# Seeding of loop semaphores with initial credits and trimming of repeated waits in the GLA head loop and the MLA row-sum spill

A Trainium2 kernel in raw Bass, reviewed for correctness before it was run.

## The reference

~~~python
import math
import jax
import jax.numpy as jnp
from jax import lax
import numpy as np
D_MODEL = 1024
BATCH = 1
SEQ = 1024
DEPTH = 2
CHUNK = 64
Q_BLOCK = 128
N_MIXERS = 3
EPS = 1e-6
NEG_INF = -1e30
D_FF = 4 * D_MODEL
N_MOD = 6
GLA_HEADS = 4
GLA_DK = D_MODEL // (2 * GLA_HEADS)
GLA_DV = D_MODEL // GLA_HEADS
GLA_GATE_RANK = 16
GLA_GATE_TEMP = 16.0
GLA_KW = GLA_HEADS * GLA_DK
GLA_VW = GLA_HEADS * GLA_DV
GLA_IN = 2 * GLA_KW + 2 * GLA_VW + GLA_GATE_RANK
GLA_SPLITS = [GLA_KW, 2 * GLA_KW, 2 * GLA_KW + GLA_VW, 2 * GLA_KW + 2 * GLA_VW]
MLA_HEADS = 16
MLA_NOPE = 64
MLA_ROPE = 32
MLA_V = 64
MLA_Q_RANK = 384
MLA_KV_RANK = 256
MLA_IN = MLA_Q_RANK + MLA_KV_RANK + MLA_ROPE
ROPE_THETA = 10000.0
GDN_K_HEADS = 8
GDN_V_HEADS = 16
GDN_DK = 128
GDN_DV = 128
GDN_CONV = 4
GDN_QKW = GDN_K_HEADS * GDN_DK
GDN_VW = GDN_V_HEADS * GDN_DV
GDN_CONV_W = 2 * GDN_QKW + GDN_VW
GDN_IN = GDN_CONV_W + GDN_VW + 2 * GDN_V_HEADS
GDN_SPLITS = [GDN_CONV_W, GDN_CONV_W + GDN_VW, GDN_CONV_W + GDN_VW + GDN_V_HEADS]
N_GLA = len(range(0, DEPTH, N_MIXERS))
N_MLA = len(range(1, DEPTH, N_MIXERS))
N_GDN = len(range(2, DEPTH, N_MIXERS))
kernel_name = "chunk_causal_hybrid_gla_mla_gdn_trunk"
def rms_norm(x, g):
    xf = x.astype(jnp.float32)
    y = xf * lax.rsqrt(jnp.mean(xf * xf, axis=-1, keepdims=True) + EPS)
    return (y * g.astype(jnp.float32)).astype(x.dtype)
def l2_normalize(x):
    return x * lax.rsqrt(jnp.sum(x * x, axis=-1, keepdims=True) + EPS)
def to_chunks(t, heads):
    b, s = t.shape[0], t.shape[1]
    return t.reshape(b, s // CHUNK, CHUNK, heads, -1).transpose(1, 0, 3, 2, 4)
def from_chunks(t):
    nc, b, h, l, d = t.shape
    return t.transpose(1, 0, 3, 2, 4).reshape(b, nc * l, h, d)
def gla_mixer(h, w_in, w_gate_up, b_gate, head_g, w_out):
    b, s, _ = h.shape
    f32 = jnp.float32
    q, k, v, r, g_lr = jnp.split(h @ w_in, GLA_SPLITS, axis=-1)
    log_a = jax.nn.log_sigmoid((g_lr @ w_gate_up + b_gate).astype(f32)) / GLA_GATE_TEMP
    qc = to_chunks(q.astype(f32) * GLA_DK ** -0.5, GLA_HEADS)
    kc = to_chunks(k.astype(f32), GLA_HEADS)
    vc = to_chunks(v.astype(f32), GLA_HEADS)
    cum = jnp.cumsum(to_chunks(log_a, GLA_HEADS), axis=3)
    k_end = kc * jnp.exp(cum[..., -1:, :] - cum)
    dec = jnp.exp(cum[..., -1, :])
    def step(state, inp):
        d, ke, vv, qq = inp
        state = d[..., :, None] * state + jnp.einsum('bhlk,bhlv->bhkv', ke, vv)
        return state, jnp.einsum('bhlk,bhkv->bhlv', qq, state)
    s0 = jnp.zeros((b, GLA_HEADS, GLA_DK, GLA_DV), f32)
    _, o = lax.scan(step, s0, (dec, k_end, vc, qc))
    o = rms_norm(from_chunks(o), head_g) * jax.nn.silu(r.astype(f32)).reshape(b, s, GLA_HEADS, GLA_DV)
    return o.reshape(b, s, GLA_VW).astype(h.dtype) @ w_out
def rope_tables(positions):
    half = MLA_ROPE // 2
    inv_freq = ROPE_THETA ** (-jnp.arange(half, dtype=jnp.float32) / half)
    ang = positions.astype(jnp.float32)[..., None] * inv_freq
    return jnp.cos(ang), jnp.sin(ang)
def apply_rope(x, cos, sin):
    x1, x2 = jnp.split(x.astype(jnp.float32), 2, axis=-1)
    return jnp.concatenate([x1 * cos - x2 * sin, x1 * sin + x2 * cos], axis=-1).astype(x.dtype)
def mla_mixer(h, positions, w_in, q_norm_g, w_uq, kv_norm_g, w_ukv, w_out):
    b, s, _ = h.shape
    c_q, c_kv, k_rope = jnp.split(h @ w_in, [MLA_Q_RANK, MLA_Q_RANK + MLA_KV_RANK], axis=-1)
    q = (rms_norm(c_q, q_norm_g) @ w_uq).reshape(b, s, MLA_HEADS, MLA_NOPE + MLA_ROPE)
    kv = (rms_norm(c_kv, kv_norm_g) @ w_ukv).reshape(b, s, MLA_HEADS, MLA_NOPE + MLA_V)
    q_nope, q_rope = jnp.split(q, [MLA_NOPE], axis=-1)
    k_nope, v = jnp.split(kv, [MLA_NOPE], axis=-1)
    cos, sin = rope_tables(positions)
    q_rope = apply_rope(q_rope, cos[:, :, None, :], sin[:, :, None, :])
    k_rope = apply_rope(k_rope, cos, sin)
    scale = (MLA_NOPE + MLA_ROPE) ** -0.5
    n_blk = s // Q_BLOCK
    key_chunk = jnp.arange(s) // CHUNK
    def blocks(t):
        return t.reshape(b, n_blk, Q_BLOCK, MLA_HEADS, -1).transpose(1, 0, 2, 3, 4)
    def attend(args):
        qn, qr, blk = args
        sc = (jnp.einsum('bqhd,bkhd->bhqk', qn, k_nope)
              + jnp.einsum('bqhr,bkr->bhqk', qr, k_rope)).astype(jnp.float32) * scale
        q_chunk = (blk * Q_BLOCK + jnp.arange(Q_BLOCK)) // CHUNK
        mask = key_chunk[None, :] <= q_chunk[:, None]
        p = jax.nn.softmax(jnp.where(mask, sc, NEG_INF), axis=-1).astype(v.dtype)
        return jnp.einsum('bhqk,bkhd->bqhd', p, v)
    o = lax.map(attend, (blocks(q_nope), blocks(q_rope), jnp.arange(n_blk)))
    o = o.transpose(1, 0, 2, 3, 4).reshape(b, s, MLA_HEADS * MLA_V)
    return o @ w_out
def causal_conv(x, w):
    s = x.shape[1]
    xp = jnp.pad(x, ((0, 0), (GDN_CONV - 1, 0), (0, 0)))
    out = xp[:, 0:s] * w[0]
    for j in range(1, GDN_CONV):
        out = out + xp[:, j:j + s] * w[j]
    return out
def gdn_mixer(h, w_in, conv_w, a_log, dt_bias, norm_g, w_out):
    b, s, _ = h.shape
    f32 = jnp.float32
    qkv, z, b_raw, a_raw = jnp.split(h @ w_in, GDN_SPLITS, axis=-1)
    qkv = jax.nn.silu(causal_conv(qkv, conv_w))
    q, k, v = jnp.split(qkv.astype(f32), [GDN_QKW, 2 * GDN_QKW], axis=-1)
    rep = GDN_V_HEADS // GDN_K_HEADS
    q = jnp.repeat(l2_normalize(q.reshape(b, s, GDN_K_HEADS, GDN_DK)), rep, axis=2) * GDN_DK ** -0.5
    k = jnp.repeat(l2_normalize(k.reshape(b, s, GDN_K_HEADS, GDN_DK)), rep, axis=2)
    beta = jax.nn.sigmoid(b_raw.astype(f32))
    g = -jnp.exp(a_log.astype(f32)) * jax.nn.softplus(a_raw.astype(f32) + dt_bias.astype(f32))
    qc = to_chunks(q.reshape(b, s, -1), GDN_V_HEADS)
    kc = to_chunks(k.reshape(b, s, -1), GDN_V_HEADS)
    vc = to_chunks(v, GDN_V_HEADS)
    bc = to_chunks(beta, GDN_V_HEADS)[..., 0]
    cum = jnp.cumsum(to_chunks(g, GDN_V_HEADS)[..., 0], axis=-1)
    strict = jnp.tril(jnp.ones((CHUNK, CHUNK), dtype=bool), -1)
    diff = jnp.where(strict, cum[..., :, None] - cum[..., None, :], 0.0)
    kk = jnp.einsum('nbhik,nbhjk->nbhij', kc, kc)
    a_mat = jnp.where(strict, bc[..., :, None] * jnp.exp(diff) * kk, 0.0)
    lhs = a_mat + jnp.eye(CHUNK, dtype=f32)
    rhs = jnp.concatenate([bc[..., None] * vc, (bc * jnp.exp(cum))[..., None] * kc], axis=-1)
    sol = lax.linalg.triangular_solve(lhs, rhs, left_side=True, lower=True, unit_diagonal=True)
    w_v, w_k = jnp.split(sol, [GDN_DV], axis=-1)
    k_end = kc * jnp.exp(cum[..., -1:] - cum)[..., None]
    dec = jnp.exp(cum[..., -1])
    def step(state, inp):
        wv, wk, ke, d, qq = inp
        u = wv - jnp.einsum('bhlk,bhkv->bhlv', wk, state)
        state = d[..., None, None] * state + jnp.einsum('bhlk,bhlv->bhkv', ke, u)
        return state, jnp.einsum('bhlk,bhkv->bhlv', qq, state)
    s0 = jnp.zeros((b, GDN_V_HEADS, GDN_DK, GDN_DV), f32)
    _, o = lax.scan(step, s0, (w_v, w_k, k_end, dec, qc))
    o = rms_norm(from_chunks(o), norm_g) * jax.nn.silu(z.astype(f32)).reshape(b, s, GDN_V_HEADS, GDN_DV)
    return o.reshape(b, s, GDN_VW).astype(h.dtype) @ w_out
def squared_relu_mlp(h, w_up, w_down):
    return jnp.square(jax.nn.relu(h @ w_up)) @ w_down
def setup_inputs(seed: int = 0) -> dict:
    key = jax.random.key(seed)
    ks = iter(jax.random.split(key, 40))
    f32 = jnp.float32
    def nrm(shape, scale):
        return jax.random.normal(next(ks), shape, f32) * scale
    def gain(shape):
        return 1.0 + nrm(shape, 0.1)
    x = nrm((BATCH, SEQ, D_MODEL), 1.0)
    c = nrm((BATCH, D_MODEL), 1.0)
    positions = jnp.broadcast_to(jnp.arange(SEQ, dtype=jnp.int32), (BATCH, SEQ))
    ada_w = nrm((DEPTH, D_MODEL, N_MOD * D_MODEL), 0.5 * D_MODEL ** -0.5)
    ada_b = nrm((DEPTH, N_MOD * D_MODEL), 0.01)
    norm_pre_g = gain((DEPTH, 2, D_MODEL))
    norm_post_g = gain((DEPTH, 2, D_MODEL))
    gla_w_in = nrm((N_GLA, D_MODEL, GLA_IN), D_MODEL ** -0.5)
    gla_w_gate_up = nrm((N_GLA, GLA_GATE_RANK, GLA_KW), GLA_GATE_RANK ** -0.5)
    gla_b_gate = nrm((N_GLA, GLA_KW), 0.1)
    gla_head_g = gain((N_GLA, GLA_DV))
    gla_w_out = nrm((N_GLA, GLA_VW, D_MODEL), GLA_VW ** -0.5)
    mla_w_in = nrm((N_MLA, D_MODEL, MLA_IN), D_MODEL ** -0.5)
    mla_q_norm_g = gain((N_MLA, MLA_Q_RANK))
    mla_w_uq = nrm((N_MLA, MLA_Q_RANK, MLA_HEADS * (MLA_NOPE + MLA_ROPE)), MLA_Q_RANK ** -0.5)
    mla_kv_norm_g = gain((N_MLA, MLA_KV_RANK))
    mla_w_ukv = nrm((N_MLA, MLA_KV_RANK, MLA_HEADS * (MLA_NOPE + MLA_V)), MLA_KV_RANK ** -0.5)
    mla_w_out = nrm((N_MLA, MLA_HEADS * MLA_V, D_MODEL), (MLA_HEADS * MLA_V) ** -0.5)
    gdn_w_in = nrm((N_GDN, D_MODEL, GDN_IN), D_MODEL ** -0.5)
    gdn_conv_w = nrm((N_GDN, GDN_CONV, GDN_CONV_W), GDN_CONV ** -0.5)
    gdn_a_log = jnp.log(jax.random.uniform(next(ks), (N_GDN, GDN_V_HEADS), f32, 1.0, 16.0))
    dt = jnp.exp(jax.random.uniform(next(ks), (N_GDN, GDN_V_HEADS), f32, math.log(1e-3), math.log(1e-1)))
    gdn_dt_bias = dt + jnp.log(-jnp.expm1(-dt))
    gdn_norm_g = gain((N_GDN, GDN_DV))
    gdn_w_out = nrm((N_GDN, GDN_VW, D_MODEL), GDN_VW ** -0.5)
    mlp_w_up = nrm((DEPTH, D_MODEL, D_FF), D_MODEL ** -0.5)
    mlp_w_down = nrm((DEPTH, D_FF, D_MODEL), D_FF ** -0.5)
    return {
        "x": x, "c": c, "positions": positions,
        "ada_w": ada_w, "ada_b": ada_b, "norm_pre_g": norm_pre_g, "norm_post_g": norm_post_g,
        "gla_w_in": gla_w_in, "gla_w_gate_up": gla_w_gate_up, "gla_b_gate": gla_b_gate,
        "gla_head_g": gla_head_g, "gla_w_out": gla_w_out,
        "mla_w_in": mla_w_in, "mla_q_norm_g": mla_q_norm_g, "mla_w_uq": mla_w_uq,
        "mla_kv_norm_g": mla_kv_norm_g, "mla_w_ukv": mla_w_ukv, "mla_w_out": mla_w_out,
        "gdn_w_in": gdn_w_in, "gdn_conv_w": gdn_conv_w, "gdn_a_log": gdn_a_log,
        "gdn_dt_bias": gdn_dt_bias, "gdn_norm_g": gdn_norm_g, "gdn_w_out": gdn_w_out,
        "mlp_w_up": mlp_w_up, "mlp_w_down": mlp_w_down,
    }
def reference(x, c, positions, ada_w, ada_b, norm_pre_g, norm_post_g,
              gla_w_in, gla_w_gate_up, gla_b_gate, gla_head_g, gla_w_out,
              mla_w_in, mla_q_norm_g, mla_w_uq, mla_kv_norm_g, mla_w_ukv, mla_w_out,
              gdn_w_in, gdn_conv_w, gdn_a_log, gdn_dt_bias, gdn_norm_g, gdn_w_out,
              mlp_w_up, mlp_w_down):
    cond = jax.nn.silu(c)
    for layer in range(DEPTH):
        mod = cond @ ada_w[layer] + ada_b[layer]
        sh_m, sc_m, gt_m, sh_f, sc_f, gt_f = [m[:, None, :] for m in jnp.split(mod, N_MOD, axis=-1)]
        h = rms_norm(x, norm_pre_g[layer, 0]) * (1.0 + sc_m) + sh_m
        kind, j = layer % N_MIXERS, layer // N_MIXERS
        if kind == 0:
            y = gla_mixer(h, gla_w_in[j], gla_w_gate_up[j], gla_b_gate[j], gla_head_g[j], gla_w_out[j])
        elif kind == 1:
            y = mla_mixer(h, positions, mla_w_in[j], mla_q_norm_g[j], mla_w_uq[j],
                          mla_kv_norm_g[j], mla_w_ukv[j], mla_w_out[j])
        else:
            y = gdn_mixer(h, gdn_w_in[j], gdn_conv_w[j], gdn_a_log[j], gdn_dt_bias[j],
                          gdn_norm_g[j], gdn_w_out[j])
        x = x + gt_m * rms_norm(y, norm_post_g[layer, 0])
        h = rms_norm(x, norm_pre_g[layer, 1]) * (1.0 + sc_f) + sh_f
        y = squared_relu_mlp(h, mlp_w_up[layer], mlp_w_down[layer])
        x = x + gt_f * rms_norm(y, norm_post_g[layer, 1])
    return x
_drawn_inputs = setup_inputs
def setup_inputs(seed=0):
    import zlib
    import numpy as np
    out = dict(_drawn_inputs(seed))
    spreads = {}
    factors = {'gla_b_gate': 4.079, 'mla_q_norm_g': 6.639}
    for name, (base, spread) in spreads.items():
        noise = np.random.default_rng([zlib.crc32(name.encode()), seed]).standard_normal(out[name].shape)
        drawn = base * np.exp(spread * noise) if base else spread * noise
        out[name] = jnp.asarray(drawn.astype(out[name].dtype))
    for name, factor in factors.items():
        out[name] = (out[name] * factor).astype(out[name].dtype)
    return out
~~~

## The kernel before

This version passed the check below.

Parts that the change does not touch are left out, as marked.

~~~python
from contextlib import ExitStack
import concourse.bass as bass
from concourse import mybir
F32 = mybir.dt.float32
F32R = mybir.dt.float32r
I32 = mybir.dt.int32
ACT = mybir.ActivationFunctionType
ALU = mybir.AluOpType
AX = mybir.AxisListType.X
ds = bass.ds
P = 128
D = 1024
S = 1024
DEPTH = 2
HALF = 512
KT = D // P
CHUNK = 64
EPS = 1e-6
GLA_HEADS, GLA_DK, GLA_DV, GLA_RANK, GLA_TEMP = 4, 128, 256, 16, 16.0
NCH = S // CHUNK
MLA_HEADS, NOPE, ROPE, MLA_V, Q_RANK, KV_RANK = 16, 64, 32, 64, 384, 256
QT, KVT = Q_RANK // P, KV_RANK // P
THETA = 10000.0
D_FF = 4 * D
FB = 256
NFB = D_FF // FB
GLA_PER_HEAD = 6
U_GLR = 0
U_GLA = 1
U_GLA_OUT = U_GLA + GLA_PER_HEAD * GLA_HEADS
U_MLP0 = U_GLA_OUT + KT
MLP_UNITS = 2 * D * D_FF // (P * 1024)
U_MLA_IN = U_MLP0 + MLP_UNITS
MLA_IN_UNITS = QT + KVT + 1
U_MLA = U_MLA_IN + MLA_IN_UNITS
U_MLA_OUT = U_MLA + MLA_HEADS
U_MLP1 = U_MLA_OUT + KT
UNITS = U_MLP1 + MLP_UNITS
N_ADA = DEPTH * 6 * KT
C_PRE = N_ADA
C_POST = C_PRE + 2 * DEPTH * KT
C_BGATE = C_POST + 2 * DEPTH * KT
C_HEADG = C_BGATE + GLA_HEADS
C_QG = C_HEADG + GLA_DV // P
C_KVG = C_QG + QT
C_FREQ = C_KVG + KVT
C_SIGN = C_FREQ + 1
NCOL = C_SIGN + 1
ADA_FIRST = 2 * KT
PI = 3.1415925
TWO_PI = (6.28125, 1.9350051879882812e-03, 3.019916050561733e-07)
ROUND = 1.5 * 2.0 ** 23
# ... lines 53 to 68 left out
def build(nc, x_in, units, ada, cols, cond_in, gate_up, pos_in, x_mid, sums_dram, out):
    ctx = ExitStack()
    AC = V = None
    with ctx:
        def sem(name):
            return ctx.enter_context(nc.semaphore(name))
        base = (nc.sbuf_base + 31) // 32 * 32
        KB = 1024
        def at(name, off, shape, dt=F32):
            return nc.alloc_sbuf_tensor_at(name, shape, dt, offset=base + off)
        X, WR, A, H, Y, T, M = 0, 32 * KB, 56 * KB, 120 * KB, 152 * KB, 184 * KB, 192 * KB
        C = 204 * KB
# ... lines 81 to 136 left out
        sums = at("sums", T, [P, S])
        sums_all = at("sums_all", T + 4 * KB, [MLA_HEADS, S])
        k_hi = [at(f"k_hi{j}", A + (8 * j) * KB, [P, S], F32R) for j in range(2)]
        k_lo = [at(f"k_lo{j}", A + (8 * j + 4) * KB, [P, S], F32R) for j in range(2)]
# ... lines 141 to 153 left out
        c_sq = [at(f"c_sq{j}", H + (52 + 2 * j) * KB, [P, HALF]) for j in range(4)]
        select = at("select", H + 40 * KB, [MLA_HEADS, S])
        recip = at("recip", H + 44 * KB, [MLA_HEADS, S])
        psum = ctx.enter_context(nc.psum_tensor("psum", [P, 8, HALF], F32))
        def ps(bank, c0=0, c1=HALF, r0=0, r1=P):
# ... lines 159 to 165 left out
        def blk(k):
            return slice(k * P, (k + 1) * P)
        def wait(eng, s, n):
            if not isinstance(n, int) or n > 0:
                eng.wait_ge(s, n)
# ... lines 171 to 185 left out
        class Norm:
            def __init__(self, name):
                self.squared = sem(f"{name}_squared")
                self.summed = sem(f"{name}_summed")
                self.rstd = sem(f"{name}_rstd")
        class Pre:
            def __init__(self, name):
# ... lines 193 to 195 left out
        NX = [Norm(f"norm_x{n}") for n in range(4)]
        NY = [Norm(f"norm_y{n}") for n in range(4)]
        PRE = [Pre(f"pre{n}") for n in range(4)]
# ... lines 199 to 201 left out
        ITEMS = [(half, k) for half in range(2) for k in range(KT)]
# ... lines 203 to 205 left out
        def act_w(act, j, u):
            if not isinstance(u, int) or u < UNITS:
                wait(act, unit_done, u - 1)
                act.wait_ge(w_loaded[j], (u - j) * 8 + 16)
                act.activation(w_hi[j][:], w_raw[j][:], ACT.Copy).then_inc(hi_ready, 1)
# ... lines 211 to 230 left out
        def act_squares(act, nm, src, items, ring):
            for n, (half, k) in enumerate(items):
                wait(act, nm.summed, n - len(ring) + 1)
                act.activation(ring[n % len(ring)][:], src[:, k, hs(half)], ACT.Square).then_inc(nm.squared, 1)
        def act_rstd(act, nm, half, bank, dst, width, seen):
            act.wait_ge(nm.summed, seen)
            AC.link(act.activation(dst[:, hs(half)], ps(bank), ACT.Ln, bias=eps[:], scale=1.0 / width))
            act.activation(dst[:, hs(half)], dst[:, hs(half)], ACT.Exp, scale=-0.5).then_inc(nm.rstd, 1)
        def pe_sums(pe, nm, items, ring, bank, first, last):
            for n, (half, k) in enumerate(items):
# ... lines 241 to 249 left out
        def act_bridge(act, n, post, pre):
# ... lines 251 to 255 left out
            if pre:
                m = pre - 1
                for idx, (half, k) in enumerate(ITEMS):
                    if post:
                        act.wait_ge(x_new[n], idx + 1)
                    wait(act, NX[m].summed, idx - 3)
                    act.activation(sq[idx % 4][:], x[:, k, hs(half)], ACT.Square).then_inc(NX[m].squared, 1)
                for half in range(2):
# ... lines 264 to 267 left out
        def dve_bridge(dve, n, post, pre):
            if post:
# ... lines 270 to 272 left out
                for idx, (half, k) in enumerate(ITEMS):
                    if k == 0:
                        dve.wait_ge(NY[n].rstd, half + 1)
                    V.link(dve.scalar_tensor_tensor(out=nt[idx % 2][:], in0=y[:, k, hs(half)],
                                                    scalar=mod[:, gate + k:gate + k + 1],
# ... lines 278 to 280 left out
            if pre:
                m = pre - 1
                shift, scale, _ = sub(m)
                for idx, (half, k) in enumerate(ITEMS):
                    if k == 0:
                        dve.wait_ge(NX[m].rstd, half + 1)
                    wait(dve, PRE[m].lo, idx - 3)
                    V.link(dve.scalar_tensor_tensor(out=nv[idx % 4][:], in0=x[:, k, hs(half)],
                                                    scalar=mod[:, scale + k:scale + k + 1],
# ... lines 290 to 319 left out
        def pe_out(pe, n, u0):
            pe.sem_inc(out_free[n], 2)
            with pe.Fori(0, KT // 2) as i:
                for d in range(2):
# ... lines 324 to 336 left out
        ADA_OUT = ADA_FIRST + GLA_PER_HEAD * GLA_HEADS
# ... lines 338 to 362 left out
        def pe_mlp(pe, m, u0):
            def run(kind, b, par, n, i):
                for d in range(2):
                    j, u = (u0 + n + d) % 2, plus(i, 8, u0 + n + d)
                    if kind == "up":
                        wait(pe, up_value[m], plus(i, 4, 2 * b + d - 1))
                        pe_unit(pe, j, u, 2 * d)
                        continue
                    pe.wait_ge(lo_ready, u + 1)
                    pe.wait_ge(up_lo[m], plus(i, 4, 2 * b + 2))
                    for q in range(4):
                        bank = 4 + 2 * (q % 2)
                        wait(pe, down_free[m], plus(i, 16, 8 * b + 4 * d + q + 1))
                        for k in range(2):
                            for p, (w, a) in enumerate(((w_hi, hid_hi), (w_hi, hid_lo), (w_lo, hid_hi))):
# ... lines 378 to 383 left out
                    last.then_inc(unit_done, 1)
            pe.sem_inc(down_free[m], 2)
            mlp_plan(run, pe.Fori)
        def act_mlp(act, m, u0, adas):
            def run(kind, b, par, n, i):
                for d in range(2):
# ... lines 390 to 395 left out
                    if kind == "up":
                        act.wait_ge(unit_done, u + 1)
                        wait(act, up_lo[m], plus(i, 4, 2 * b + d - 1))
                        act.activation(relu[d][:], pair(2 * d), ACT.Relu).then_inc(relu_ready[m], 1)
                        act.wait_ge(up_value[m], plus(i, 4, 2 * b + d + 1))
# ... lines 401 to 421 left out
                            dve.wait_ge(down_sum[m], plus(i, 12, 6 * b + 3 * d + q + 1))
                        else:
                            dve.wait_ge(unit_done, u + 1)
                        t = 4 * d + q
                        dve.tensor_tensor(y[:, t, :], y[:, t, :], pair(4 + 2 * (q % 2)), ALU.add).then_inc(down_free[m], 1)
                if i is not None and (b, kind) == (1, "down"):
                    V.leave(NFB // 2 - 1)
            dve.wait_ge(y_zeroed, m + 1)
            mlp_plan(run, dve.Fori)
        A1 = 6 * KT
        ADA_AT = {("up", 0, 0): (A1, 2), ("up", 1, 1): (A1 + 2, 2), ("down", 0, 0): (A1 + 4, 2),
                  ("up", 2, 0): (A1 + 6, 2), ("up", NFB - 1, 1): (A1 + 44, 2), ("down", NFB - 2, 0): (A1 + 46, 2)}
        gw_ready, gate_sum, gate_ln, gate_cum, decay_ready, kend = (sem(f"gla_{s}") for s in (
            "gate_weights", "gate_sum", "gate_ln", "gate_cum", "decay", "k_end"))
        a_ev, q_hi_s, q_lo_s = sem("gla_evacuated"), sem("gla_q_hi"), sem("gla_q_lo")
        tok_sum, tok_hi_s, tok_lo_s = sem("gla_transposed"), sem("gla_tok_hi"), sem("gla_tok_lo")
        kv_sum, st_new, st_hi_s, st_lo_s, o_sum, o_ev = (sem(f"gla_{s}") for s in (
            "kv_sum", "state", "state_hi", "state_lo", "o_sum", "o_evacuated"))
        o_normed, o_hi_s, o_lo_s = sem("gla_o_normed"), sem("gla_o_hi"), sem("gla_o_lo")
        NG = Norm("gla_head")
        QSCALE = GLA_DK ** -0.5
        def pe_gla(pe):
            pe_unit(pe, U_GLR % 2, U_GLR, 4)
            with pe.Fori(0, GLA_HEADS) as i:
                def u(d):
                    return (U_GLA + d) % 2, i * GLA_PER_HEAD + (U_GLA + d)
                pe.wait_ge(gw_ready, i + 1)
                pe.wait_ge(a_ev, i * 4 + 1)
                pe.wait_ge(NG.rstd, i * 2)
                for half in range(2):
                    last = pe.matmul(ps(4 + half), gate_w[:], glr[:, hs(half)], start=True, stop=True)
                last.then_inc(gate_sum, 1)
                pe.wait_ge(a_ev, i * 4)
                pe_unit(pe, *u(0), 0)
                pe.wait_ge(a_ev, i * 4 + 1)
                pe_unit(pe, *u(1), 2)
                pe.wait_ge(kend, i + 1)
                pe_unit(pe, *u(2), 0)
                pe.wait_ge(a_ev, i * 4 + 2)
                pe_unit(pe, *u(3), 2)
                pe.wait_ge(a_ev, i * 4 + 3)
                pe.wait_ge(o_ev, i * 4)
                for t in range(8):
                    if t >= 2:
                        pe.wait_ge(tok_lo_s, i * 8 + (t - 1))
                    for c, src in enumerate((g_k[:, blk(t)], g_v[:, 0, blk(t)], g_v[:, 1, blk(t)])):
                        last = pe.transpose(ps(6 + t % 2, c * P, c * P + P), src, ident[:])
                    last.then_inc(tok_sum, 1)
                pe_unit(pe, *u(4), 0)
                def kv(n):
                    t, r = n // 2, slice(64 * (n % 2), 64 * (n % 2) + 64)
                    if n >= 2:
                        pe.wait_ge(st_new, i * NCH + (n - 1))
                    for p, (k_, v_) in enumerate(((tok_hi, tok_hi), (tok_hi, tok_lo), (tok_lo, tok_hi))):
                        last = pe.matmul(ps(4 + n % 2, 0, GLA_DV), k_[r, t, 0:P], v_[r, t, P:384],
                                         start=(p == 0), stop=(p == 2))
                    last.then_inc(kv_sum, 1)
                def read(m):
                    pe.wait_ge(st_lo_s, i * NCH + (m + 1))
                    if m % 4 == 0 and m >= 8:
                        pe.wait_ge(o_ev, i * 4 + (m // 4 - 1))
                    cs = slice(m * CHUNK, (m + 1) * CHUNK)
                    for dt in range(2):
                        c0 = dt * 256 + (m % 4) * CHUNK
                        for p, (s_, q_) in enumerate(((st_hi, g_hi), (st_hi, g_lo), (st_lo, g_hi))):
                            last = pe.matmul(ps(6 + (m // 4) % 2, c0, c0 + CHUNK), s_[m % 2][:, blk(dt)],
                                             q_[:, cs], start=(p == 0), stop=(p == 2))
                    last.then_inc(o_sum, 1)
                def scan(n):
                    kv(n)
                    if n:
                        read(n - 1)
                pe.wait_ge(q_lo_s, i + 1)
                pe.wait_ge(tok_lo_s, i * 8 + 8)
                pe_unit(pe, *u(5), 2, between=scan)
                read(NCH - 1)
                for half in range(2):
                    pe.wait_ge(NG.squared, i * 4 + (half * 2 + 2))
                    for dt in range(2):
                        last = pe.matmul(ps(4 + half), ones[:], g_v[:, dt, hs(half)], start=(dt == 0), stop=(dt == 1))
                    last.then_inc(NG.summed, 1)
            pe.wait_ge(o_lo_s, KT)
        def act_gla(act):
            act_w(act, U_GLR % 2, U_GLR + 2)
            act.wait_ge(unit_done, U_GLR + 1)
            act.activation(glr[:], pair(4, 0, GLA_RANK), ACT.Copy).then_inc(a_ev, 1)
            with act.Fori(0, GLA_HEADS) as i:
                AC.enter(i, 2 + 2)
                def unit(d):
                    act_w(act, (U_GLA + d) % 2, i * GLA_PER_HEAD + (U_GLA + d + 2))
                    act_ada_load(act, (ADA_FIRST + d + 1) % 2, i * GLA_PER_HEAD + (ADA_FIRST + d + 1))
                    act.wait_ge(unit_done, i * GLA_PER_HEAD + (U_GLA + d + 1))
                act.wait_ge(gate_sum, i + 1)
                AC.link(act.activation(g_t1[:], pair(4), ACT.Abs, bias=gla_b[:]))
                AC.link(act.activation(g_t1[:], g_t1[:], ACT.Exp, scale=-1.0))
                act.activation(g_t1[:], g_t1[:], ACT.Ln, bias=ones[:, 0:1]).then_inc(gate_ln, 1)
                act.wait_ge(gate_cum, i + 1)
                act.activation(g_t2[:], g_t2[:], ACT.Exp, scale=1.0 / GLA_TEMP).then_inc(decay_ready, 1)
                act.activation(dec[:], g_t1[:].rearrange("p (n l) -> p n l", l=CHUNK)[:, :, CHUNK - 1],
                               ACT.Exp, scale=1.0 / GLA_TEMP).then_inc(decay_ready, 1)
                unit(0)
                for dt in range(2):
                    unit(1 + dt)
                    act.activation(g_v[:, dt, :], pair(2 - 2 * dt), ACT.Copy).then_inc(a_ev, 1)
                unit(3)
                act.activation(g_hi[:], pair(2), ACT.Copy, scale=QSCALE).then_inc(q_hi_s, 1)
                for t in range(8):
                    act.wait_ge(tok_sum, i * 8 + (t + 1))
                    act.activation(tok_hi[:, t, :], ps(6 + t % 2, 0, 384), ACT.Copy).then_inc(tok_hi_s, 1)
                unit(4)
                act.activation(g_r[:, 0, :], pair(0), ACT.Silu).then_inc(a_ev, 1)
                def leave(g):
                    act.wait_ge(o_sum, i * NCH + (4 * g + 4))
                    act.activation(g_v[:, :, 256 * g:256 * g + 256], ps(6 + g % 2).rearrange("p (a l) -> p a l", a=2),
                                   ACT.Square).then_inc(NG.squared, 1)
                    act.activation(o_all[:, ds(i * 2, 2), 256 * g:256 * g + 256],
                                   ps(6 + g % 2).rearrange("p (a l) -> p a l", a=2), ACT.Copy).then_inc(o_ev, 1)
                for n in range(NCH):
                    act.wait_ge(st_new, i * NCH + (n + 1))
# ... lines 541 to 546 left out
                unit(5)
                act.activation(g_r[:, 1, :], pair(2), ACT.Silu).then_inc(a_ev, 1)
                for half in range(2):
                    act.wait_ge(NG.summed, i * 2 + (half + 1))
                    AC.link(act.activation(g_t2[:, hs(half)], ps(4 + half), ACT.Ln, bias=eps[:], scale=1.0 / GLA_DV))
                    act.activation(g_t2[:, hs(half)], g_t2[:, hs(half)], ACT.Exp, scale=-0.5).then_inc(NG.rstd, 1)
                AC.leave(GLA_HEADS)
            for k in range(KT):
# ... lines 555 to 558 left out
        def dve_gla(dve):
            with dve.Fori(0, GLA_HEADS) as i:
# ... lines 561 to 585 left out
                dve.scalar_tensor_tensor(out=g_lo[:], in0=pair(2), scalar=QSCALE, in1=f(g_hi[:]), op0=ALU.mult,
                                         op1=ALU.subtract).then_inc(q_lo_s, 1)
                for t in range(8):
                    dve.wait_ge(tok_hi_s, i * 8 + (t + 1))
                    dve.tensor_tensor(tok_lo[:, t, :], ps(6 + t % 2, 0, 384), f(tok_hi[:, t, :]),
                                      ALU.subtract).then_inc(tok_lo_s, 1)
                ada_col(4)
                V.link(dve.memset(st[1][:], 0.0))
                def state(n):
                    dve.wait_ge(kv_sum, i * NCH + (n + 1))
                    if n == 0:
                        dve.wait_ge(decay_ready, i * 2 + 2)
                    else:
                        dve.wait_ge(st_new, i * NCH + n)
                    dve.scalar_tensor_tensor(out=st[n % 2][:], in0=st[(n + 1) % 2][:], scalar=dec[:, n:n + 1],
                                             in1=ps(4 + n % 2, 0, GLA_DV), op0=ALU.mult,
                                             op1=ALU.add).then_inc(st_new, 1)
                state(0)
                for n in range(NCH):
                    dve.wait_ge(st_hi_s, i * NCH + (n + 1))
                    if n >= 2:
                        dve.wait_ge(o_sum, i * NCH + (n - 1))
                    dve.tensor_tensor(st_lo[n % 2][:], st[n % 2][:], f(st_hi[n % 2][:]), ALU.subtract).then_inc(st_lo_s, 1)
                    if n + 1 < NCH:
                        state(n + 1)
                ada_col(5)
                dve.wait_ge(a_ev, i * 4 + 5)
                for half in range(2):
                    dve.wait_ge(NG.rstd, i * 2 + (half + 1))
                    for dt in range(2):
                        o = o_all[:, ds(i * 2 + dt, 1), hs(half)].rearrange("p a n -> p (a n)")
                        V.link(dve.scalar_tensor_tensor(out=o, in0=o, scalar=col[:, C_HEADG + dt:C_HEADG + dt + 1],
                                                        in1=g_t2[:, hs(half)], op0=ALU.mult, op1=ALU.mult))
                        dve.tensor_tensor(o, o, g_r[:, dt, hs(half)], ALU.mult).then_inc(o_normed, 1)
                V.leave(GLA_HEADS)
            for k in range(KT):
                dve.wait_ge(o_hi_s, k + 1)
                dve.tensor_tensor(a_lo[:, k, :], o_all[:, k, :], f(a_hi[:, k, :]), ALU.subtract).then_inc(o_lo_s, 1)
        NQ, NKV = Norm("mla_q"), Norm("mla_kv")
        ang_s, sin_s, tables = sem("rope_angles"), sem("rope_sines"), sem("rope_tables")
        pos_loaded, ident_s = sem("positions_loaded"), sem("identity_rounded")
        c_ev, kr_s, c_val, c_hi_s, c_lo_s = (sem(f"mla_{s}") for s in ("c_evacuated", "k_rope", "c_value", "c_hi", "c_lo"))
        fixed_s, pad_s = sem("mla_shared_rows"), sem("mla_pads")
        sc_sum, p_exp, p_hi_s, p_lo_s, pv_done = (sem(f"mla_{s}") for s in (
            "scores", "p_exp", "p_hi", "p_lo", "pv_done"))
        prep, qf_s, rp_s, qhi_s, qlo_s, khi_s, klo_s, vf_s = (sem(f"mla_{s}") for s in (
            "projected", "q_copied", "q_roped", "q_hi", "q_lo", "k_hi", "k_lo", "v_copied"))
        vt_sum, vhi_s, vlo_s, mx_sum, mx_used, mx_s, row_sum, row_s = (sem(f"mla_{s}") for s in (
            "v_transposed", "v_hi", "v_lo", "max_scores", "max_read", "max", "max_rows", "max_row_set"))
        sums_back = sem("mla_sums_back")
        o_out, sums_kept = sem("mla_o_evacuated"), [sem(f"mla_sums_kept{j}") for j in range(2)]
        sel_s, rec_s, bc_sum, on_s, oh_s, ol_s = (sem(f"mla_{s}") for s in (
            "selector", "reciprocals", "reciprocals_spread", "o_normed", "o_hi", "o_lo"))
        SM = (NOPE + ROPE) ** -0.5
        R0, R1, R2 = NOPE, NOPE + ROPE, NOPE + 2 * ROPE
        DT = NOPE + ROPE
        QI = [(half, k) for half in range(2) for k in range(QT)]
        KI = [(half, k) for half in range(2) for k in range(QT, QT + KVT)]
        BLOCKS = [(half, j, max(P * j, HALF * half), HALF * (half + 1)) for half in range(2) for j in range(4 * half + 4)]
        NB = len(BLOCKS)
        def pe_mla_in(pe):
            for m in range(MLA_IN_UNITS):
                u = U_MLA_IN + m
                wait(pe, c_ev, m - 1)
                pe_unit(pe, u % 2, u, 2 * (m % 2))
            pe_sums(pe, NQ, QI, c_sq, 4, 0, QT - 1)
# ... lines 652 to 683 left out
        def dve_mla_in(dve):
            dve.wait_ge(pos_loaded, 16)
            F, G = slice(R0, R1), col[R0:R1, C_FREQ:C_FREQ + 1]
# ... lines 687 to 700 left out
            for half in range(2):
                V.link(dve.tensor_tensor(rope_t[F], ps(b + half, r0=R1, r1=R2), sin_t[F, hs(half)], ALU.mult))
                last = V.mark(dve.tensor_tensor(krope[F, hs(half)], krope[F, hs(half)], rope_t[F], ALU.add))
                dve.wait_ge(dve_s, last)
            dve.sem_inc(kr_s, 1)
            for m in range(QT + KVT):
                r = (rstd_q if m < QT else rstd_kv)
                dve.wait_ge(NQ.rstd if m < QT else NKV.rstd, 2)
                dve.scalar_tensor_tensor(out=c_f[:, m, :], in0=c_f[:, m, :], scalar=col[:, C_QG + m:C_QG + m + 1],
                                         in1=r[:], op0=ALU.mult, op1=ALU.mult).then_inc(c_val, 1)
# ... lines 711 to 716 left out
        def pool_pads(pool):
# ... lines 718 to 720 left out
            for j in range(2):
                c = MLA_V * (1 - j)
                for t, v in ((k_hi[j][DT:DT + 1], -1.0), (k_lo[j][DT:DT + 1], 0.0), (q_lo[j][DT:DT + 1], 0.0),
                             (v_lo[j][:, :, c:c + 64], 0.0), (v_hi[j][:, :, c + 1:c + 64], 0.0),
                             (v_hi[j][:, :, c:c + 1], 1.0)):
                    wait(pool, pad_s, n)
                    pool.memset(f(t), v).then_inc(pad_s, 1)
                    n += 1
            pool.wait_ge(pad_s, n)
        def pe_prep(pe, s, h, j, i):
            def c(k, d=0):
                return plus(i, 2 * k, k * h + d)
            if s < 4:
# ... lines 734 to 736 left out
                if kind == 0:
                    wait(pe, mx_used, c(8))
                else:
                    wait(pe, row_s, c(1))
                tiles = range(QT) if kind == 0 else range(QT, QT + KVT)
                for t in tiles:
# ... lines 743 to 777 left out
        def act_prep(act, s, h, j, i):
            def c(k, d=0):
                return plus(i, 2 * k, k * h + d)
            if s < 4:
                kind, half = s // 2, s % 2
                projected(act, s, h, i)
                if kind == 0:
                    wait(act, qlo_s, c(2, half - 1))
                    act.activation(q_f[0:R0, hs(half)], ps(4 + s, r1=R0), ACT.Copy).then_inc(qf_s, 1)
                else:
# ... lines 788 to 802 left out
        def dve_prep(dve, s, h, j, i):
# ... lines 804 to 826 left out
            elif 6 <= s < 10:
# ... lines 828 to 833 left out
                if s == 9:
                    dve.wait_ge(mx_used, c(8, 8))
                    dve.wait_ge(dve_s, V.at())
                    V.link(dve.tensor_tensor(mx[64:128], mx[64:128], mx2[64:128], ALU.max))
                    wait(dve, row_s, c(1))
                    dve.tensor_copy(mx_r[:], mx[:]).then_inc(mx_s, 1)
        PREP_V = 2 * 2 + 8 + 1
# ... lines 841 to 856 left out
                    pe.wait_ge(p_exp, c(NB, s + 1))
                    for p, (k_, q_) in enumerate(((k_hi, q_hi), (k_hi, q_lo), (k_lo, q_hi))):
                        last = pe.matmul(ps(2 + s % 2, 0, q1 - q0), k_[j][0:DT + 1, blk(t)], q_[j][0:DT + 1, q0:q1],
                                         start=(p == 0), stop=(p == 2))
                    last.then_inc(sc_sum, 1)
                if follow:
                    pe_prep(pe, s, h + 1, 1 - j, i)
                if s >= 3:
                    m = s - 3
                    half, t, q0, q1 = BLOCKS[m]
                    pe.wait_ge(p_lo_s, c(NB, m + 5))
                    if t == 0:
                        pe.wait_ge(o_out, c(2, half + 1))
                    b0 = q0 - HALF * half
                    for p, (v_, p_) in enumerate(((v_hi, p_hi), (v_hi, p_lo), (v_lo, p_hi))):
                        last = pe.matmul(ps(half, b0, HALF), v_[j][:, t, :], p_[m % 4][:, 0:q1 - q0],
                                         start=(t == 0 and p == 0), stop=(t == 4 * half + 3 and p == 2))
                    last.then_inc(pv_done, 1)
        def act_head(act, h, j, i, follow):
            def c(k, d=0):
                return plus(i, 2 * k, k * h + d)
            rows = slice(64 * j, 64 * j + 64)
            srow = 64 * (1 - j)
            def leave(half):
                act.wait_ge(pv_done, c(NB, (4 if half == 0 else NB) + 4))
                act.wait_ge(consts, 5)
                act.activation(o_un[rows, ds(plus(i, 1, h // 2), 1), hs(half)].rearrange("p a n -> p (a n)"),
                               ps(half, r0=64 * j, r1=64 * j + 64), ACT.Copy)
                wait(act, sums_kept[j], plus(i, 16, 8 * (h - j)))
                act.activation(sums[srow:srow + 1, hs(half)], ps(half, r0=srow, r1=srow + 1), ACT.Copy).then_inc(o_out, 1)
            for s in range(NB + 3):
                if s < NB:
                    half, t, q0, q1 = BLOCKS[s]
                    act.wait_ge(sc_sum, c(NB, s + 1))
                    act.wait_ge(p_lo_s, c(NB, s + 1))
                    act.activation(p_f[s % 4][:, 0:q1 - q0], ps(2 + s % 2, 0, q1 - q0), ACT.Exp,
                                   scale=SM).then_inc(p_exp, 1)
                if follow:
                    act_prep(act, s, h + 1, 1 - j, i)
                if s == 7:
                    leave(0)
            leave(1)
            act.wait_ge(o_out, c(2, 4))
            act.dma_start(sums_dram[ds(plus(i, 2, h), 1), :], sums[srow:srow + 1, :]).then_inc(sums_kept[j], 16)
        def dve_head(dve, h, j, i, follow):
            for s in range(NB + 3):
                if s < NB:
                    half, t, q0, q1 = BLOCKS[s]
                    dve.wait_ge(p_exp, plus(i, 2 * NB, NB * h + s + 3))
                    if q0 == P * t:
                        V.link(dve.memset(p_f[s % 4][64:128, 0:CHUNK], 0.0))
                    dve.wait_ge(pv_done, plus(i, 2 * NB, NB * h + s + 1))
                    dve.tensor_copy(p_hi[s % 4][:, 0:q1 - q0], p_f[s % 4][:, 0:q1 - q0]).then_inc(p_hi_s, 1)
                if follow:
                    dve_prep(dve, s, h + 1, 1 - j, i)
        def pool_head(pool, h, j, i, follow):
            for s in range(NB):
# ... lines 914 to 919 left out
        def mla_heads(eng, head, prep_step, steps=None):
            for s in range(NB + 1):
                if s == 5 and prep_step is pe_prep:
                    pe_v_ready(eng, 0, None)
                prep_step(eng, s, 0, 0, None)
            with eng.Fori(0, MLA_HEADS // 2 - 1) as i:
                if steps:
                    steps.enter(i, 2 * (8 + PREP_V))
                head(eng, 0, 0, i, True)
                head(eng, 1, 1, i, True)
                if steps:
                    steps.leave(MLA_HEADS // 2 - 1)
            head(eng, MLA_HEADS - 2, 0, None, True)
            head(eng, MLA_HEADS - 1, 1, None, False)
        def pool_prep(pool, s, h, j, i):
            if s == 4:
                pool_w(pool, (U_MLA + j) % 2, U_MLA + h + 2)
        def all_kept(eng):
            eng.wait_ge(sums_back, 16)
        def pe_mla_norm(pe):
            pe.wait_ge(sel_s, 3)
            pe.wait_ge(o_out, 2 * MLA_HEADS + 2)
            for m in range(KT):
                if m >= 4:
                    pe.wait_ge(on_s, m - 3)
                for half in range(2):
                    pe.wait_ge(rec_s, half + 1)
                    last = pe.matmul(ps(2 * (m % 4) + half), select[:, blk(m)], recip[:, hs(half)], start=True, stop=True)
                last.then_inc(bc_sum, 1)
            pe.wait_ge(ol_s, KT)
        def dve_mla_norm(dve):
            all_kept(dve)
            for half in range(2):
                dve.reciprocal(recip[:, hs(half)], sums_all[:, hs(half)]).then_inc(rec_s, 1)
            for m in range(KT):
                dve.wait_ge(bc_sum, m + 1)
                dve.tensor_tensor(o_un[:, m, :], o_un[:, m, :], pair(2 * (m % 4)), ALU.mult).then_inc(on_s, 1)
                if m:
                    low(dve, m - 1)
            low(dve, KT - 1)
        def low(dve, m):
            dve.wait_ge(oh_s, m + 1)
            dve.tensor_tensor(a_lo[:, m, :], o_un[:, m, :], f(a_hi[:, m, :]), ALU.subtract).then_inc(ol_s, 1)
        def act_mla_norm(act):
            for j in range(2):
                act.wait_ge(sums_kept[j], 16 * MLA_HEADS // 2)
            act.dma_start(sums_all[:], sums_dram).then_inc(sums_back, 16)
            for m in range(KT):
                act.wait_ge(on_s, m + 1)
                act.activation(a_hi[:, m, :], o_un[:, m, :], ACT.Copy).then_inc(oh_s, 1)
            act.wait_ge(ol_s, KT)
            act.dma_start(x[:], x_mid).then_inc(x_loaded[2], 16)
        def pool_select(pool):
            all_kept(pool)
            pool.memset(select[:], 1.0).then_inc(sel_s, 1)
            pool.wait_ge(sel_s, 1)
            pool.affine_select(out=select[:], in_=select[:], compare_op=ALU.is_ge, fill=0.0, base=0,
                               pattern=[[1, S]], channel_multiplier=-MLA_V).then_inc(sel_s, 1)
            pool.wait_ge(sel_s, 2)
            pool.affine_select(out=select[:], in_=select[:], compare_op=ALU.is_ge, fill=0.0, base=MLA_V - 1,
                               pattern=[[-1, S]], channel_multiplier=MLA_V).then_inc(sel_s, 1)
        Y_DONE = [(out_free[0], KT + 2), (down_free[0], 8 * NFB + 2), (out_free[1], KT + 2), (down_free[1], 8 * NFB + 2)]
        with nc.Block() as block:
            @block.sync
            def _(sp):
                def load(j, u):
                    sp.dma_start(w_raw[j][:], units[ds(u, 1)].rearrange("a p n -> p (a n)")).then_inc(w_loaded[j], 16)
                sp.dma_start(x[:], x_in).then_inc(x_loaded[0], 16)
                sp.dma_start(col[:], cols).then_inc(par_in, 16)
                sp.dma_start(gate_all[:], gate_up).then_inc(par_in, 16)
                for u in range(2):
                    load(u, u)
                with sp.Fori(0, (UNITS - 2) // 2) as i:
                    for d in range(2):
# ... lines 994 to 1003 left out
            def _(pool):
# ... lines 1005 to 1024 left out
                pool_pads(pool)
                pool.sem_inc(p_lo_s, 4)
                mla_heads(pool, pool_head, pool_prep)
                pool_select(pool)
                pool_units(pool, U_MLA_OUT, KT)
                zero_y(2)
                pool_pre(pool, 3)
                pool_units(pool, U_MLP1, MLP_UNITS - 2)
            @block.scalar
            def _(act):
                nonlocal AC
                AC = Steps(act, act_s)
                act.dma_start(cond[:], cond_in).then_inc(cond_loaded, 16)
                act.dma_start(ada_first[:], ada[0:ADA_FIRST].rearrange("a p n -> p a n")).then_inc(ada_in, 16)
                act_ada_load(act, ADA_FIRST % 2, ADA_FIRST)
                act.wait_ge(cond_loaded, 16)
                act.activation(cond[:], cond[:], ACT.Silu).then_inc(cond_ready, 1)
                for u in range(2):
                    act_w(act, u, u)
                act.wait_ge(consts, 5)
                act.wait_ge(x_loaded[0], 16)
                act_bridge(act, None, False, 1)
                act_gla(act)
                act_out(act, 0, U_GLA_OUT, True)
                act_bridge(act, 0, True, 2)
                act_mlp(act, 0, U_MLP0, True)
                act_bridge(act, 1, True, 3)
                act_mla_in(act)
                act.sem_inc(p_exp, 2)
                act.sem_inc(o_out, 2)
                mla_heads(act, act_head, act_prep)
                act_mla_norm(act)
                act_out(act, 1, U_MLA_OUT, False)
                act_bridge(act, 2, True, 4)
                act_mlp(act, 1, U_MLP1, False)
                act_bridge(act, 3, True, 0)
            @block.vector
            def _(dve):
                nonlocal V
                V = Steps(dve, dve_s)
                def fold(count, *which):
                    for n, what in which:
                        dve_fold(dve, n, what)
                    dve.wait_ge(folded, count)
                dve.wait_ge(par_in, 32)
                dve.wait_ge(cond_ready, 1)
                dve.wait_ge(ada_in, 16)
                for a in range(ADA_FIRST):
                    dve_ada(dve, V, a % 2, a, ada_first[:, a, :])
                dve.wait_ge(ada_done, ADA_FIRST)
                fold(1, (0, "scale"))
                dve.wait_ge(consts, 5)
                dve_bridge(dve, None, False, 1)
                dve_gla(dve)
                dve_out_adas(dve)
                dve.wait_ge(ada_done, 6 * KT)
                fold(4, (0, "gate"), (1, "scale"), (1, "gate"))
                dve_bridge(dve, 0, True, 2)
                dve_mlp(dve, 0, U_MLP0, True)
# ... lines 1084 to 1093 left out
            def _(pe):
# ... lines 1095 to 1106 left out
                pe.wait_ge(ident_s, 1)
                pe.sem_inc(pv_done, 4)
                mla_heads(pe, pe_head, pe_prep)
                pe_mla_norm(pe)
# ... lines 1111 to 1115 left out
def kernel(**inputs):
# ... lines 1117 to 1144 left out
    parts += [tiles(w[:, :Q_RANK + KV_RANK]), tiles(np.concatenate([zero, kr, kr[:, half:], kr[:, :half]], axis=1))]
    wq = g["mla_w_uq"][0].reshape(QT, P, MLA_HEADS, NOPE + ROPE)
    wq = np.concatenate([wq, wq[..., NOPE + half:], wq[..., NOPE:NOPE + half]], axis=-1)
    wkv = g["mla_w_ukv"][0].reshape(KVT, P, MLA_HEADS, NOPE + MLA_V)
    heads = np.concatenate([wq, wkv, np.zeros((KT - QT - KVT, P, MLA_HEADS, P), wq.dtype)], axis=0)
    parts += [heads.transpose(2, 1, 0, 3).reshape(MLA_HEADS, P, 1024), tiles(g["mla_w_out"][0]), mlp(1)]
    units = np.ascontiguousarray(np.concatenate(parts))
    assert units.shape == (UNITS, P, 1024)
# ... lines 1153 to 1157 left out
    place[NOPE:NOPE + ROPE, 0] = np.tile(freq, 2)
# ... lines 1159 to 1172 left out
    args = [nc.dram_tensor(n, a.shape, mybir.dt.from_np(a.dtype), kind="ExternalInput").ap() for n, a in arrays.items()]
    x_mid = nc.dram_tensor("x_mid", (P, KT, S), F32, kind="Internal").ap()
    sums = nc.dram_tensor("sums", (MLA_HEADS, S), F32, kind="Internal").ap()
    out = nc.dram_tensor("out", (P, KT, S), F32, kind="ExternalOutput").ap()
# ... lines 1177 to 1180 left out
~~~

## The change

Several waits inside hardware loops asked for a count of zero on the first trip, because nothing had used the buffer yet. The change gives those semaphores an initial credit: two on `NG.rstd`, four on `o_ev` and sixteen on each `sums_kept[j]`. Every wait on them is raised by the same amount, so each trip waits for a positive count. It also drops two waits on `a_ev` in the PE's head loop that an earlier wait in the same trip already covers.

~~~diff
--- before.py
+++ after.py
@@ -446,22 +446,20 @@
                 def u(d):
                     return (U_GLA + d) % 2, i * GLA_PER_HEAD + (U_GLA + d)
                 pe.wait_ge(gw_ready, i + 1)
                 pe.wait_ge(a_ev, i * 4 + 1)
-                pe.wait_ge(NG.rstd, i * 2)
+                pe.wait_ge(NG.rstd, i * 2 + 2)
                 for half in range(2):
                     last = pe.matmul(ps(4 + half), gate_w[:], glr[:, hs(half)], start=True, stop=True)
                 last.then_inc(gate_sum, 1)
-                pe.wait_ge(a_ev, i * 4)
                 pe_unit(pe, *u(0), 0)
-                pe.wait_ge(a_ev, i * 4 + 1)
                 pe_unit(pe, *u(1), 2)
                 pe.wait_ge(kend, i + 1)
                 pe_unit(pe, *u(2), 0)
                 pe.wait_ge(a_ev, i * 4 + 2)
                 pe_unit(pe, *u(3), 2)
                 pe.wait_ge(a_ev, i * 4 + 3)
-                pe.wait_ge(o_ev, i * 4)
+                pe.wait_ge(o_ev, i * 4 + 4)
                 for t in range(8):
                     if t >= 2:
                         pe.wait_ge(tok_lo_s, i * 8 + (t - 1))
                     for c, src in enumerate((g_k[:, blk(t)], g_v[:, 0, blk(t)], g_v[:, 1, blk(t)])):
@@ -478,9 +476,9 @@
                     last.then_inc(kv_sum, 1)
                 def read(m):
                     pe.wait_ge(st_lo_s, i * NCH + (m + 1))
                     if m % 4 == 0 and m >= 8:
-                        pe.wait_ge(o_ev, i * 4 + (m // 4 - 1))
+                        pe.wait_ge(o_ev, i * 4 + (m // 4 + 3))
                     cs = slice(m * CHUNK, (m + 1) * CHUNK)
                     for dt in range(2):
                         c0 = dt * 256 + (m % 4) * CHUNK
                         for p, (s_, q_) in enumerate(((st_hi, g_hi), (st_hi, g_lo), (st_lo, g_hi))):
@@ -504,8 +502,10 @@
         def act_gla(act):
             act_w(act, U_GLR % 2, U_GLR + 2)
             act.wait_ge(unit_done, U_GLR + 1)
             act.activation(glr[:], pair(4, 0, GLA_RANK), ACT.Copy).then_inc(a_ev, 1)
+            act.sem_inc(NG.rstd, 2)
+            act.sem_inc(o_ev, 4)
             with act.Fori(0, GLA_HEADS) as i:
                 AC.enter(i, 2 + 2)
                 def unit(d):
                     act_w(act, (U_GLA + d) % 2, i * GLA_PER_HEAD + (U_GLA + d + 2))
@@ -610,9 +610,9 @@
                         state(n + 1)
                 ada_col(5)
                 dve.wait_ge(a_ev, i * 4 + 5)
                 for half in range(2):
-                    dve.wait_ge(NG.rstd, i * 2 + (half + 1))
+                    dve.wait_ge(NG.rstd, i * 2 + (half + 3))
                     for dt in range(2):
                         o = o_all[:, ds(i * 2 + dt, 1), hs(half)].rearrange("p a n -> p (a n)")
                         V.link(dve.scalar_tensor_tensor(out=o, in0=o, scalar=col[:, C_HEADG + dt:C_HEADG + dt + 1],
                                                         in1=g_t2[:, hs(half)], op0=ALU.mult, op1=ALU.mult))
@@ -881,9 +881,9 @@
                 act.wait_ge(pv_done, c(NB, (4 if half == 0 else NB) + 4))
                 act.wait_ge(consts, 5)
                 act.activation(o_un[rows, ds(plus(i, 1, h // 2), 1), hs(half)].rearrange("p a n -> p (a n)"),
                                ps(half, r0=64 * j, r1=64 * j + 64), ACT.Copy)
-                wait(act, sums_kept[j], plus(i, 16, 8 * (h - j)))
+                act.wait_ge(sums_kept[j], plus(i, 16, 8 * (h - j) + 16))
                 act.activation(sums[srow:srow + 1, hs(half)], ps(half, r0=srow, r1=srow + 1), ACT.Copy).then_inc(o_out, 1)
             for s in range(NB + 3):
                 if s < NB:
                     half, t, q0, q1 = BLOCKS[s]
@@ -961,9 +961,9 @@
             dve.wait_ge(oh_s, m + 1)
             dve.tensor_tensor(a_lo[:, m, :], o_un[:, m, :], f(a_hi[:, m, :]), ALU.subtract).then_inc(ol_s, 1)
         def act_mla_norm(act):
             for j in range(2):
-                act.wait_ge(sums_kept[j], 16 * MLA_HEADS // 2)
+                act.wait_ge(sums_kept[j], 16 * MLA_HEADS // 2 + 16)
             act.dma_start(sums_all[:], sums_dram).then_inc(sums_back, 16)
             for m in range(KT):
                 act.wait_ge(on_s, m + 1)
                 act.activation(a_hi[:, m, :], o_un[:, m, :], ACT.Copy).then_inc(oh_s, 1)
@@ -1051,8 +1051,10 @@
                 act_bridge(act, 1, True, 3)
                 act_mla_in(act)
                 act.sem_inc(p_exp, 2)
                 act.sem_inc(o_out, 2)
+                for j in range(2):
+                    act.sem_inc(sums_kept[j], 16)
                 mla_heads(act, act_head, act_prep)
                 act_mla_norm(act)
                 act_out(act, 1, U_MLA_OUT, False)
                 act_bridge(act, 2, True, 4)
~~~

## The check

The check is the build for the chip, then a run in the instruction-level simulator with its race detector on. The run must end, and the outputs must be finite and agree with the reference within bounds. The ways it can end:

A. it passes
B. a data race: two accesses to the same memory (SBUF, PSUM or DRAM) that nothing orders, a PSUM bank conflict among them
C. a semaphore race: a wait that different increments can meet, or an increment or clear that is not ordered with a wait and can change what the wait sees
D. deadlock or hang: instructions wait on each other for ever, whether the build finds the cycle, the simulator stops, or the run times out
E. NaN or inf turns up in an output or on the way
F. wrong values: finite, but they differ from the reference by more than the check allows
G. a read of memory that was never written or still holds another tile's data, or an access out of bounds
H. the build refuses the kernel: no space, an operand or instruction that the hardware rules do not allow, or a check of the builder such as low-precision accumulation
I. the chip stops the program with an error

## The review, before the run

**Dropped `a_ev` waits.** `a_ev` gets one increment for `glr` and four per head: two `g_v` copies and two `g_r` Silus. At the top of trip i the PE still executes `pe.wait_ge(a_ev, i * 4 + 1)`, which means every evacuation of earlier heads is done. The deleted waits asked for `i * 4` and `i * 4 + 1`, so they were implied. Bank pair 0 (`u(0)`) was last evacuated by `g_r[:, 0, :]`, count 4i. Bank pair 2 (`u(1)`) was last evacuated by `g_r[:, 1, :]`, count 4i+1. Both are covered. The later `i * 4 + 2` and `i * 4 + 3` waits remain.

**`NG.rstd`.** The credit is 2, then ACT adds two per head, so before head i the total is 2i+2.
- The PE waits for `i * 2 + 2` before it overwrites banks 4 and 5. This still means ACT's Ln reads of those banks in head i-1 are done.
- DVE waits for `i * 2 + (half + 3)`, which is 3 and 4 on trip 0 and 9 and 10 on trip 3. The final total is 10, so there is no early pass and no starvation.

**`o_ev`.** The credit is 4, then four per head.
- The transposes into banks 6 and 7 wait for `i * 4 + 4`, the full previous head.
- In `read(m)`, m=8 waits for 4i+5 and m=12 for 4i+6. These are `leave(0)` and `leave(1)` of this head, which free bank 6 and then bank 7. The old values were 4i+1 and 4i+2, so the shift is exact.

**Order of these credits.** Both `sem_inc` calls sit on ACT before its loop, and all other increments shown for the two semaphores also come from ACT. The PE's first such wait follows `a_ev >= 1`. In `act_gla`, apart from the weight load awaited in `act_w`, ACT reaches the credits after waiting only for the `U_GLR` unit, which the PE issues before its loop, so no cycle arises. Crediting from the producing engine is already done with `act.sem_inc(p_exp, 2)`.

**`sums_kept[j]`.** This deserves the least trust, because a semaphore incremented by DMA now also receives an engine increment. The Trainium skill's DMA page advises a dedicated semaphore that is zero at first DMA use.
- The credit is 16, so completion values stay multiples of 16.
- In the loop h equals j, so the wait is 16i+16: the credit plus the i earlier DMAs of that parity.
- Heads 14 and 15 have h-j = 14 and wait for 112+16 = 128, after seven DMAs.
- `act_mla_norm` waits for 128+16 = 144, after eight DMAs.
- The credit, waits and `dma_start` calls are all issued by ACT. The next DMA of a parity is issued only after the previous one has been waited for, in `leave`. A wait therefore has only one set of increments that can meet it, and an unfinished DMA cannot be masked by a later one.
- A semaphore credited by its waiter and then raised by another agent already exists: `pe.sem_inc(down_free[m], 2)` with DVE's increments. A builder or detector rule against mixing DMA and engine increments remains possible, but nothing shown states one as a check.

**The `sums` row.** The Copy into `sums[srow:srow + 1, ...]` still waits for the earlier DMA that reads that row. The DMA still waits for both halves through `o_out >= 2h + 4`.

**Step counts.** `AC.enter(i, 2 + 2)` counts links, and `sem_inc` is not one. No link was added or removed.

**Unseen lines.** A left-out wait on `o_ev` or `NG.rstd` with an old count would now be too weak. DVE's omitted gate section seems to need neither, since DVE waited for `NG.rstd` at the end of its previous trip.

**Data and numerics.** No operand, address, shape, dtype or arithmetic changes, so values and initialisation stand as in the passing version.

Chances: A 89%, B 2%, C 4%, D 2%, E 0.3%, F 0.7%, G 0.5%, H 1.2%, I 0.3%.
Forecast: A

## The result

The version passed the check.

## Which parts matter

Each of these was run through the same check:

- the change without its part at lines 454 to 463 (from `pe.wait_ge(a_ev, i * 4)`) of the kernel before: passed the check
- the change without its part at lines 508 to 614 (from `with act.Fori(0, GLA_HEADS) as i:`) of the kernel before: deadlocked ("DeadlockException: Deadlock detected! / simulate(): machine quiescent with 16 timeline(s) still parked — deadlock: /   core 0 I-2587: parked on SemWait { wait: SyncWait { sync_type: semaphore, id: 178, ant_name: Some("gla_gate_ln"), wait_mode: sem_ge_reg, wait_value: None, wait_reg: Some("DVE_tmp_2583") }, receive_overhead_ns: 7 }")
- the change without its part at lines 965 to 1055 (from `act.wait_ge(sums_kept[j], 16 * MLA_HEADS // 2)`) of the kernel before: deadlocked ("DeadlockException: Deadlock detected! / simulate(): machine quiescent with 12 timeline(s) still parked — deadlock: /   core 0 I-1784: parked on SemWait { wait: SyncWait { sync_type: semaphore, id: 241, ant_name: Some("mla_sums_kept0"), wait_mode: sem_ge_reg, wait_value: None, wait_reg: Some("Activation_tmp_1781") }, receive_overhead_ns: 8 }")

## Why

The change holds because each credit is matched by an equal rise in every changed wait, and ACT reaches each credit without needing anything that waits for it.

**GLA credits.** `act.sem_inc(NG.rstd, 2)` and `act.sem_inc(o_ev, 4)` stand on ACT before its `Fori`. In `act_gla`, ACT reaches them after the weight load awaited in `act_w` and the `U_GLR` unit, which the PE issues before its own loop.

On trip 0 the PE comes to `pe.wait_ge(NG.rstd, i * 2 + 2)` before the gate matmuls that raise `gate_sum`. ACT waits for `gate_sum` early in its trip and raises `NG.rstd` only at the end. Without the credit, the PE waits for ACT's end of trip while ACT waits for the PE's gate matmul.

The run without the ACT credits and the DVE rise deadlocked. The printed waiter is on `gla_gate_ln` with a DVE register, which fits: ACT raises `gate_ln` after `gate_sum`, so DVE is stuck behind that pair. The other parked timelines are not printed.

**DVE's end of head.** `dve.wait_ge(NG.rstd, i * 2 + (half + 3))` asks for 3 and 4 on trip 0 and for 9 and 10 on trip 3. The total reaches 2 + 8 = 10. Left at `half + 1` with the credit in place, trip 0 would ask for 1 and 2. The credit alone would meet those, and DVE could read `g_t2` before ACT's Exp wrote it (not run).

**Banks 6 and 7.** `read(8)` and `read(12)` wait for 4i+5 and 4i+6, which are `leave(0)` and `leave(1)` of the same head. With the old +1 and +2, the credit would meet them before those evacuations (not run, and lines 541 to 546 might order the accesses anyway).

The run without lines 454 to 463 put back both `a_ev` waits and the old `o_ev` wait, `i * 4`. With the credit, that value requires only head i-2, yet the run passed. The code explains it. The PE has already waited for `NG.rstd` at 2i+2. The previous head's second `rstd` needs `NG.summed`, which needs the Square in `leave(3)`. ACT issues the `o_ev` Copy right after that Square, ahead of the final Exp. The transposes' own `o_ev` wait is therefore a second cover.

**Dropped `a_ev` waits.** `pe.wait_ge(a_ev, i * 4 + 1)` at the top of the trip asks for at least as much as either deleted wait. The full version and the run with them restored both pass.

**Row sums.** ACT issues the credit, then in `leave` waits for 16i+16 in the loop and for 128 for heads 14 and 15. At the end it waits for 144, which is 16 + 8·16. The wait comes before the `dma_start` that would raise the same semaphore. Without the credit, ACT on head 0 waits for a DMA that it would itself issue later.

The run without the credit and the final rise deadlocked on `mla_sums_kept0` with an Activation register, exactly that wait. With the credit but the final wait left at 128, seven DMAs would satisfy it and the read of `sums_dram` could precede the eighth DMA of that parity (not run).

**Not settled.** No run isolates the rise at the PE's `NG.rstd` wait, in `read`, or in `leave`. The failing runs each removed a group of credits together with one raised wait, so they show that each group is needed under the raised waits left in. They do not show that the `o_ev` credit alone is needed, or that each rise is.

## On a chip

The simulator accepted an engine increment of 16 on `sums_kept[j]` before its first DMA, while the Trainium skill's page "DMA: Bandwidth & Descriptors" says to dedicate a semaphore to the DMA and that it must be 0 at first DMA use. This version breaks that rule. Whether a credit of exactly 16 goes wrong on a chip was not run.

## The review in hindsight

The forecast was right. The deciding step was counting credits against waits with real trip numbers: `NG.rstd` ending at 10, `read(8)` at 4i+5, `sums_kept[j]` at 16i+16, 128 and 144. Placing each credit in code order also mattered: apart from the weight load awaited in `act_w`, "ACT reaches the credits after waiting only for the `U_GLR` unit". The two deadlocked runs show that, with the raised waits left in, the kernel does not get through its loops once either group of credits is taken out.

The place named as least trustworthy, a DMA semaphore with an engine credit, proved sound under this check. The review itself left open a rule against mixing DMA and engine increments, though it called the skill page's "must be 0" mere advice. `pe.sem_inc(down_free[m], 2)` with DVE's increments is a precedent for a credit from the waiting engine, but not for mixing engine and DMA increments. The stronger argument was the other one in the review: ACT issues the credit, the waits and the DMAs in order, with one DMA per semaphore in flight.

The review treated the transposes' `o_ev` wait as simply shifted. It did not notice that `NG.rstd` at 2i+2 already covers it, which the passing run with `i * 4` agrees with. That did not affect the verdict.

## What to carry to other kernels

When waits are raised so that the first trip asks for a positive count, find the credit for each semaphore and check that the crediting engine reaches it without needing the waiter's later work; two runs here deadlocked when credits were taken out under raised waits. Then check the opposite slip, a wait left at its old count, which becomes weaker by the size of the credit. Such a weak wait can still pass when an earlier wait covers it, as the run with `o_ev` at `i * 4` did, so a pass does not show that every count is right. A credit on a semaphore that a DMA raises needs separate care: the skill's rule cited above is that it must be 0 at first DMA use, and a pass in the simulator does not lift that rule.
